# A change to a kernel

A Trainium2 kernel in raw Bass for eight cores. Each change is traced through the code before it is run; then its result is given, and at the end why.

## The inputs

From the reference program:

~~~python
D_MODEL = 1024
BATCH = 8
SEQ = 2048
DEPTH = 1
DEC_BATCH = 32
DEC_SEQ = 1
PAST_LEN = 8192
PAGE_SIZE = 128
D_MIX = D_MODEL
D_ATT = D_MIX // 2
D_SSM = D_MIX - D_ATT
ATT_HEAD_DIM = 64
N_ATT_HEADS = D_ATT // (2 * ATT_HEAD_DIM)
KD = 2 * ATT_HEAD_DIM
V_HEAD_DIM = 2 * ATT_HEAD_DIM
ROT_DIM = ATT_HEAD_DIM // 4
ROPE_THETA = 500000.0
SSM_GROUP = 16
N_SSM_GROUPS = D_SSM // SSM_GROUP
SSM_STATE = 64
D_FF = 2816
CONV_W = 3
Q_BLOCK = 128
NORM_EPS = 1e-6
SUBLN_EPS = 1e-5
NEG_INF = -1e30
D_PROJ = 3 * D_ATT + D_SSM
def setup_inputs(seed: int = 0) -> dict:
    key = jax.random.key(seed)
    ks = jax.random.split(key, 32)
    f32 = jnp.float32
    n_pages = PAST_LEN // PAGE_SIZE
    n_used = DEC_BATCH * n_pages
    n_pool = (n_used * 5 + 3) // 4
    nrm = lambda k, shape, s: jax.random.normal(k, shape, f32) * s
    page_table = jax.random.permutation(ks[0], n_pool)[:n_used].reshape(DEC_BATCH, n_pages).astype(jnp.int32)
    n_idx = jnp.arange(SSM_STATE, dtype=f32)
    return {
        'x_prompt': nrm(ks[1], (BATCH, SEQ, D_MODEL), 1.0),
        'x_sample': nrm(ks[2], (DEC_BATCH, DEC_SEQ, D_MODEL), 1.0),
        'cache_k': nrm(ks[3], (DEPTH, n_pool, PAGE_SIZE, N_ATT_HEADS, KD), 1.0),
        'cache_v': nrm(ks[4], (DEPTH, n_pool, PAGE_SIZE, N_ATT_HEADS, V_HEAD_DIM), 1.0),
        'state_ssm_re': nrm(ks[5], (DEPTH, DEC_BATCH, N_SSM_GROUPS, SSM_STATE), 0.5),
        'state_ssm_im': nrm(ks[6], (DEPTH, DEC_BATCH, N_SSM_GROUPS, SSM_STATE), 0.5),
        'state_conv': nrm(ks[7], (DEPTH, DEC_BATCH, CONV_W - 1, D_FF), 1.0),
        'page_table': page_table,
        'norm_mix': 1.0 + nrm(ks[8], (DEPTH, D_MODEL), 0.02),
        'w_in': nrm(ks[9], (DEPTH, D_MODEL, D_PROJ), D_MODEL ** -0.5),
        'lambda_q1': nrm(ks[10], (DEPTH, ATT_HEAD_DIM), 0.1),
        'lambda_k1': nrm(ks[11], (DEPTH, ATT_HEAD_DIM), 0.1),
        'lambda_q2': nrm(ks[12], (DEPTH, ATT_HEAD_DIM), 0.1),
        'lambda_k2': nrm(ks[13], (DEPTH, ATT_HEAD_DIM), 0.1),
        'subln_g': 1.0 + nrm(ks[14], (DEPTH, V_HEAD_DIM), 0.02),
        'ssm_a_re': -0.5 + nrm(ks[15], (DEPTH, N_SSM_GROUPS, SSM_STATE), 0.01),
        'ssm_a_im': math.pi * n_idx + nrm(ks[16], (DEPTH, N_SSM_GROUPS, SSM_STATE), 0.01),
        'ssm_log_dt': jax.random.uniform(ks[17], (DEPTH, N_SSM_GROUPS), f32, math.log(1e-3), math.log(1e-1)),
        'ssm_b_re': nrm(ks[18], (DEPTH, N_SSM_GROUPS, SSM_STATE, SSM_GROUP), (2.0 * SSM_GROUP) ** -0.5),
        'ssm_b_im': nrm(ks[19], (DEPTH, N_SSM_GROUPS, SSM_STATE, SSM_GROUP), (2.0 * SSM_GROUP) ** -0.5),
        'ssm_c_re': nrm(ks[20], (DEPTH, N_SSM_GROUPS, SSM_GROUP, SSM_STATE), (2.0 * SSM_STATE) ** -0.5),
        'ssm_c_im': nrm(ks[21], (DEPTH, N_SSM_GROUPS, SSM_GROUP, SSM_STATE), (2.0 * SSM_STATE) ** -0.5),
        'ssm_d': nrm(ks[22], (DEPTH, D_SSM), 1.0),
        'w_glu': nrm(ks[23], (DEPTH, D_SSM, D_SSM), D_SSM ** -0.5),
        'w_o': nrm(ks[24], (DEPTH, D_MIX, D_MODEL), D_MIX ** -0.5),
        'norm_ffn': 1.0 + nrm(ks[25], (DEPTH, D_MODEL), 0.02),
        'w_up': nrm(ks[26], (DEPTH, D_MODEL, 2 * D_FF), D_MODEL ** -0.5),
        'conv_w': nrm(ks[27], (DEPTH, CONV_W, D_FF), CONV_W ** -0.5),
        'conv_b': nrm(ks[28], (DEPTH, D_FF), 0.02),
        'w_down': nrm(ks[29], (DEPTH, D_FF, D_MODEL), D_FF ** -0.5),
        'final_norm': 1.0 + nrm(ks[30], (D_MODEL,), 0.02),
    }
~~~

## The kernel

This version passes the check below. Parts that the changes do not touch are left out, as marked.

~~~python
import math
import numpy as np
from contextlib import ExitStack
import concourse.bass as bass
import concourse.mybir as mybir
from concourse.bass_utils import run_bass_kernel_spmd
F32 = mybir.dt.float32
BF16 = mybir.dt.bfloat16
I32 = mybir.dt.int32
ALU = mybir.AluOpType
AF = mybir.ActivationFunctionType
AX = mybir.AxisListType
# ... lines 13 to 19 left out
NFC = DFF // 128
# ... lines 21 to 60 left out
    F = lambda name, shape, dt=F32: g.sb(name, shape, dt, st)
# ... lines 62 to 99 left out
def entry_stage(g):
    pe, dve, act, pool, sp = g.pe, g.dve, g.act, g.pool, g.sp
    with ExitStack() as st:
        F = lambda name, shape, dt=F32: g.sb(name, shape, dt, st)
# ... lines 104 to 125 left out
        bq, bs, cq, cs = g.raws = [at("raw_" + n_, [128, 2, 16, 16], F32, g.top_at + 2048 * k) for k, n_ in enumerate(("bq", "bs", "cq", "cs"))]
# ... lines 127 to 131 left out
        s_ss, s_ms, s_r, s_xb, s_tr, s_hn = (g.sem("e_" + k) for k in ("ss", "ms", "r", "xb", "tr", "hn"))
# ... lines 133 to 151 left out
        def sp_all():
# ... lines 153 to 161 left out
            for p, (c0, n) in enumerate(ORDER_IN):
# ... lines 163 to 173 left out
        def pool_root(p):
            n = rows(p)
            if p:
                pool.wait_ge(s_r, p)
            pool.tensor_scalar(out=rr[:n, p, 1:2], in0=rr[:n, p, 0:1], scalar1=1.0 / D, scalar2=EPS, op0=ALU.mult, op1=ALU.add)._wait_ge(s_ss, p + 1).then_inc(s_ms, 1)
            pool.tensor_tensor(out=rr[:n, p, 2:3], in0=rr[:n, p, 1:2], in1=half[:n, :], op=ALU.pow)._wait_ge(s_ms, p + 1).then_inc(s_r, 1)
        def pool_w(cb):
            pool.dma_start(out=winb[:, cb], in_=g.w_in[cb]).then_inc(s_w[cb], 16)
        def pool_all():
# ... lines 183 to 192 left out
            pool_root(0), pool_root(1)
# ... lines 194 to 199 left out
            for p in range(17):
                if p + 2 < 17:
                    pool_root(p + 2)
# ... lines 203 to 288 left out
        def act_all():
# ... lines 290 to 293 left out
            for p, (c0, n) in enumerate(ORDER_IN):
# ... lines 295 to 329 left out
        def dve_rope(p):
# ... lines 331 to 339 left out
            for t, (a, b) in enumerate(((x1, cs), (x2, sn), (x2, cs), (x1, sn))):
                o.up(dve.tensor_tensor(out=rtmp[:n, t], in0=a, in1=b, op=ALU.mult))
            dve.tensor_tensor(out=x1, in0=rtmp[:n, 0], in1=rtmp[:n, 1], op=ALU.subtract)._wait_ge(o.h, o.n).then_inc(s_rope, 1)
# ... lines 343 to 377 left out
def ssm_columns(g):
    dve, act, sp, od = g.dve, g.act, g.sp, g.own_dve
# ... lines 380 to 411 left out
    def dve_columns():
# ... lines 413 to 420 left out
        t(22, 22, 21, ALU.subtract)
# ... lines 422 to 432 left out
        od.up(dve.tensor_copy(out=cr(8), in_=pwi[:, 1, :]))
# ... lines 434 to 436 left out
        t(11, 8, 0, ALU.mult), t(12, 9, 1, ALU.mult), t(11, 11, 12, ALU.subtract), t(14, 11, 10, ALU.mult)
        t(24, 4, 4, ALU.mult), t(23, 24, 24, ALU.mult), t(25, 23, 23, ALU.mult)
        def cmul(o_re, o_im, a_re, a_im, b_re, b_im, k):
# ... lines 440 to 442 left out
            dve_own(dve.tensor_tensor(out=o_re, in0=m0, in1=m1, op=ALU.subtract))
# ... lines 444 to 453 left out
def ssm_stage(g):
    pe, dve, act, pool, sp = g.pe, g.dve, g.act, g.pool, g.sp
    mixT = g.mixT
    od, op = g.own_dve, g.own_pool
    with ExitStack() as st:
        F = lambda name, shape, dt=F32: g.sb(name, shape, dt, st)
# ... lines 460 to 467 left out
        tA, tB, w_ = (at(n_, [128, 2, 256], F32, sc_at + 2048 * k) for k, n_ in enumerate(("tA", "tB", "w_")))
        yf = [at("yf%d" % j, [128, 512], F32, sc_at + 8192 + 2048 * j) for j in range(2)]
        uA, uB = (at(n_, [128, 2, 256], F32, sc_at + 12288 + 2048 * k) for k, n_ in enumerate(("uA", "uB")))
# ... lines 471 to 496 left out
        py = [g.ps("py%d" % j, [128, 512], F32, st) for j in range(2)]
# ... lines 498 to 580 left out
        def dve_turns(q):
# ... lines 582 to 592 left out
            dve.tensor_tensor(out=et1[:], in0=et1[:], in1=et2[:], op=ALU.subtract)._wait_ge(od.h, od.n).then_inc(s_fr, 1)
# ... lines 594 to 611 left out
        def dve_scan(n):
# ... lines 613 to 624 left out
            od.up(dve.tensor_tensor(out=w_[:, 1, :], in0=tA[:, 1, :], in1=tB[:, 0, :], op=ALU.subtract))
# ... lines 626 to 631 left out
        def pool_turn(n):
# ... lines 633 to 641 left out
            op.up(pool.tensor_tensor(out=hb[j][:, 0, 2:258], in0=uA[:, 0, :], in1=uB[:, 1, :], op=ALU.subtract)._wait_ge(op.h, op.n))
# ... lines 643 to 690 left out
        def dve_samples():
# ... lines 692 to 698 left out
            dve_own(dve.tensor_tensor(out=hs[:, 0, 0], in0=hs[:, 1, 0], in1=hs[:, 2, 0], op=ALU.subtract))
# ... lines 700 to 718 left out
        def pe_gate():
# ... lines 720 to 722 left out
            for k, (co, b) in enumerate(GLU):
# ... lines 724 to 731 left out
        def act_gate():
            act.wait_ge(s_yf, 16)
            act.wait_ge(s_y8, 16)
            for k, (co, b) in enumerate(GLU):
# ... lines 736 to 739 left out
        def dve_gate():
            dve.wait_ge(s_yT, 36 * 16)
            for k, (co, b) in enumerate(GLU):
# ... lines 743 to 748 left out
        def dve_final():
# ... lines 750 to 756 left out
            dve_own(dve.tensor_tensor(out=gl[:, 2, 0, :], in0=gl[:, 1, 0, :], in1=gl[:, 3, 0, :], op=ALU.subtract))
            dve.tensor_tensor(out=gl[:, 2, 1, :], in0=gl[:, 1, 1, :], in1=gl[:, 3, 1, :], op=ALU.add)._wait_ge(od.h, od.n).then_inc(s_hf, 1)
        def pe_all():
            pe_weights()
            pe.wait_ge(s_wB, 8)
            pe_samples_in()
            pe.wait_ge(s_u8, 512)
            pe_in(0), pe_in(1)
            pe_within()
            for n in range(16):
                if 1 <= n < 15:
                    pe_in(n + 1)
                if n == 1:
                    pe_samples_out()
                pe_out(n)
            pe_gate()
        def dve_all():
            dve_matrices()
            dve_samples()
            dve.wait_ge(od.h, od.n)
            dve.wait_ge(s_fr, 2)
            for n in range(17):
                if n in (2, 6):
                    dve_turns(2 + n // 4)
                if n < 16:
                    dve_scan(n)
                if n >= 1:
                    dve_skip(n - 1)
                if n == 2:
                    dve_samples_skip()
            dve_final()
            dve_gate()
        def act_all():
            act_matrices()
            act_weights()
            act_turns(1), act_turns_last(1)
            act_samples()
            for n in range(17):
                if n in (4, 8):
                    act_turns(1 + n // 4), act_turns_last(1 + n // 4)
                if n < 16:
                    act_last(n)
                if n >= 1:
                    act_gelu(n - 1)
                if n == 2:
                    act_samples_gelu()
            act_gate()
        def pool_all():
            pool_load()
            for n in range(16):
                if n % 4 == 0:
                    pool.wait_ge(s_et, 3 * (n // 4) + 3)
                if n == 15:
                    pool.wait_ge(s_pb, 16)
                    for kc in range(4):
                        pool.dma_start(out=wgb[:, kc, :], in_=g.w_glu[kc * 128:(kc + 1) * 128, :]).then_inc(s_win, 16)
                pool_turn(n)
            pool.wait_ge(s_py, 16)
            pool.wait_ge(s_el, 8)
            pool.wait_ge(s_yT, 36 * 16)
            pool.wait_ge(s_h, 16)
            for T in range(4):
                pool_gather_v(g, T), pool_gather_k(g, 16 + T, g.kt)
        sp_load(), sp_out()
        pe_all(), dve_all(), act_all(), pool_all()
        g.stage_end()
def attn_stage(g):
    pe, dve, act, pool, sp = g.pe, g.dve, g.act, g.pool, g.sp
    qT, kT, vA, mixT, idb, idf = g.qT, g.kT, g.vA, g.mixT, g.idb, g.idf
    od, sc = g.own_dve, g.sc
    with ExitStack() as st_:
        F = lambda name, shape, dt=F32: g.sb(name, shape, dt, st_)
        lv = F("lv", [128, 4, 64])
        lam = F("lam", [128, 8])
        gs = F("gs", [128, 128])
        trf = F("trf", [128, 128])
        negm = F("negm", [128, 128], BF16)
        psS = [g.ps("psS%d" % j, [128, 512], F32, st_) for j in range(3)]
        psO = g.ps("psO", [128, 3, 512], F32, st_)
        accO = lambda i: psO[:, i // 3, i % 3 * 129:i % 3 * 129 + 129]
        pmx = g.ps("pmix", [128, 512], F32, st_)
# ... lines 838 to 844 stand in the diff
        ob = F("aob", [128, 4, 128], BF16)
        selt = F("s_sel", [NSC, NSC, 128])
        m0 = F("s_m0", [128, 1])
        kt_, vb_ = g.kt, g.vb
        qbc = [F("s_qbc%d" % j, [128, 512]) for j in range(2)]
        pdz = F("s_pdz", [128, 64, 4, NSC], BF16)
        zz = F("s_zz", [128, 6, 8])
        sself = F("s_self", [NSC, 4, 8])
        prs = F("s_prs", [NSC, 512])
        coef = F("s_coef", [NSC, 2, 8])
        osm = F("s_osm", [NSC, 4, 128])
        vall = F("s_vall", [16, 512])
        sob = F("s_ob", [NSC, 4, 128], BF16)
        assert g.nc.sbuf_base <= g.buf_at, (g.nc.sbuf_base, g.buf_at)
        g.sb("s_bufs", [128, (g.buf_at + 49152 - up32(g.nc.sbuf_base)) // 4], F32, st_)
        osb = [F("osb%d" % j, [128, 8, 129]) for j in range(2)]
        s_par, s_lam, s_lex, s_parok, s_neg = (g.sem("a_" + k) for k in ("par", "lam", "lex", "parok", "neg"))
        s_qk, s_ex, s_av, s_osb = (g.sem("a_" + k) for k in ("qk", "ex", "av", "osb"))
        s_of, s_sq, s_ms, s_rt, s_ob, s_tp, s_mx = (g.sem("a_" + k) for k in ("of", "sq", "ms", "rt", "ob", "tp", "mx"))
        s_sin, s_slf, s_slx = (g.sem("a_" + k) for k in ("sin", "slf", "slx"))
        s_sel = g.sem("a_sel")
        s_vb, s_v = g.v_in, g.v_done
        s_qb = [g.sem("a_qb%d" % j) for j in range(2)]
        s_sx, s_z, s_pz, s_pdz, s_pm = (g.sem("a_" + k) for k in ("sx", "z", "pz", "pdz", "pm"))
        STEPS = [(gi, kb) for gi in range(16) for kb in range(4 * (gi % 4) + 4)]
        last_m = [m for m, (gi, kb) in enumerate(STEPS) if kb == 4 * (gi % 4) + 3]
        ORDER = []
        for s_ in range(NSC):
            for jj in range(16):
# ... lines 874 to 880 stand in the diff
            return od.up(ins)
        def sp_params():
            sp.dma_start(out=trf[:], in_=g.trimask).then_inc(s_neg, 16)
            sp.dma_start(out=lv[:].rearrange("p a b -> p (a b)"), in_=AP(g.lamv.tensor, 0, [[0, 128], [1, 256]])).then_inc(s_par, 16)
            sp.dma_start(out=gs[:], in_=AP(g.gsub.tensor, 0, [[0, 128], [1, 128]])).then_inc(s_par, 16)
            sp.dma_start(out=selt[:], in_=g.selq).then_inc(s_sin, 16)
            sp.dma_start(out=m0[:], in_=g.mask0).then_inc(s_sin, 16)
        def dve_params():
            dve.wait_ge(s_neg, 16)
            dve.tensor_scalar(out=negm[:], in0=trf[:], scalar1=-1.0, scalar2=1e30, op0=ALU.add, op1=ALU.mult).then_inc(s_parok, 1)
            dve.wait_ge(s_par, 32)
            od.up(dve.memset(half[:], -0.5))
            od.up(dve.tensor_scalar(out=gs[:], in0=gs[:], scalar1=1.0 - LAM_INIT, scalar2=None, op0=ALU.mult))
            od.up(dve.tensor_tensor(out=lv[:, 0, :], in0=lv[:, 0, :], in1=lv[:, 1, :], op=ALU.mult))
            od.up(dve.tensor_tensor(out=lv[:, 2, :], in0=lv[:, 2, :], in1=lv[:, 3, :], op=ALU.mult))
            dve_own(dve.reduce_sum(out=lam[:, 1:2], in_=lv[:, 0, :], axis=AX.X))
            dve.reduce_sum(out=lam[:, 2:3], in_=lv[:, 2, :], axis=AX.X).then_inc(s_lam, 1)
            dve.wait_ge(s_lex, 1)
            dve_own(dve.tensor_tensor(out=lam[:, 0:1], in0=lam[:, 1:2], in1=lam[:, 2:3], op=ALU.subtract))
            dve_own(dve.tensor_scalar(out=lam[:, 0:1], in0=lam[:, 0:1], scalar1=LAM_INIT, scalar2=None, op0=ALU.add))
            od.up(dve.memset(coef[:], 0.0))
            dve_own(dve.tensor_tensor(out=prs[:, :], in0=g.qsf[:, :], in1=g.ksf[:, :], op=ALU.mult))
            dve.reduce_sum(out=sself[:, 0, :], in_=prs[:, :].rearrange("p (a d) -> p a d", d=64), axis=AX.X)._wait_ge(od.h, od.n).then_inc(s_slf, 1)
            dve.wait_ge(s_slf, 1)
        def act_params():
            act.activation(out=lam[:, 1:3], in_=lam[:, 1:3], func=AF.Exp)._wait_ge(s_lam, 1).then_inc(s_lex, 1)
            act.activation(out=sself[:, 1, :], in_=sself[:, 0, :], func=AF.Exp, scale=0.125)._wait_ge(s_slf, 1).then_inc(s_slx, 1)
        def pool_params():
            pool.memset(pdz[:], 0.0).then_inc(s_pm, 1)
        def pool_sample(kind, s_, jj):
            T = 16 * s_ + jj
            if kind == "k":
                if T + 4 < 64:
                    pool_gather_k(g, T + 4, kt_)
            else:
                if jj == 0 and s_:
                    pool.memset(pdz[:, :, :, s_ - 1], 0.0)._wait_ge(s_v, 16 * s_).then_inc(s_pm, 1)
                if T + 4 < 64:
                    pool_gather_v(g, T + 4)
        def sp_samples():
            for s_ in range(1, NSC):
                if s_ == 3:
                    sp.wait_ge(g.k_prod, 32)
                sp.dma_start(out=qbc[s_ % 2][:], in_=AP(g.qscr.tensor, s_ * 512, [[0, 128], [1, 512]])).then_inc(s_qb[s_ % 2], 16)
        def dve_sample(kind, s_, jj):
            T = 16 * s_ + jj
            if kind == "k":
                if jj == 0:
                    dve.wait_ge(s_pdz, s_)
                dve_key(g, T, kt_, qbc[s_ % 2], s_qb[s_ % 2], 16 * ((s_ - 1) // 2 + 1))
            elif jj == 0:
                z4 = lambda r: zz[:, r, :].rearrange("p (h c) -> p h c", c=2)
                sc4 = sc[:].rearrange("p t (h c) -> p t h c", c=2)
                dve.wait_ge(s_sx, s_ + 1)
                dve_own(dve.reduce_sum(out=zz[:, 0, :], in_=sc[:].rearrange("p t a -> p a t"), axis=AX.X))
                dve.wait_ge(s_pz, 2 * s_ + 1)
                dve.scalar_tensor_tensor(out=zz[:, 0, :], in0=pz[:, 0:8], scalar=m0[:, 0:1], in1=zz[:, 0, :], op0=ALU.mult, op1=ALU.add)._wait_ge(od.h, od.n).then_inc(s_z, 1)
                od.up(dve.reciprocal(out=zz[:, 1, :], in_=pz[:, 8:16])._wait_ge(s_pz, 2 * s_ + 2))
                dve_own(dve.tensor_scalar(out=zz[:, 2, :], in0=zz[:, 1, :], scalar1=lam[:, 0:1], scalar2=None, op0=ALU.mult))
                for r_ in range(2):
                    dve_own(dve.scalar_tensor_tensor(out=coef[:, r_, :], in0=zz[0:NSC, 1 + r_, :], scalar=idf[0:NSC, s_:s_ + 1], in1=coef[:, r_, :], op0=ALU.mult, op1=ALU.add))
                od.up(dve.tensor_tensor(out=sc4[:, :, :, 0], in0=sc4[:, :, :, 0], in1=z4(1)[:, :, 0].unsqueeze(1).to_broadcast([128, 64, 4]), op=ALU.mult))
                od.up(dve.tensor_tensor(out=sc4[:, :, :, 1], in0=sc4[:, :, :, 1], in1=z4(2)[:, :, 1].unsqueeze(1).to_broadcast([128, 64, 4]), op=ALU.mult))
                dve.wait_ge(s_pm, 1)
                dve.tensor_tensor(out=pdz[:, :, :, s_], in0=sc4[:, :, :, 0], in1=sc4[:, :, :, 1], op=ALU.subtract)._wait_ge(od.h, od.n).then_inc(s_pdz, 1)
        def act_sample(kind, s_, jj):
            if kind == "v" and jj == 0:
                act.activation(out=sc[:], in_=sc[:], func=AF.Exp, scale=0.125)._wait_ge(g.k_red, 16 * (s_ + 1)).then_inc(s_sx, 1)
        def pe_sample(m, kind, s_, jj):
            if kind == "k":
# ... lines 951 to 957 stand in the diff
                pe.matmul(pz[:, 0:8], lhsT=selt[:, s_, :], rhs=sself[:, 1, :], start=True, stop=True).then_inc(s_pz, 1)
                pe.wait_ge(s_z, s_ + 1)
                pe.matmul(pz[:, 8:16], lhsT=g.ones_f[:, :], rhs=zz[:, 0, :], start=True, stop=True).then_inc(s_pz, 1)
                pe.wait_ge(s_pdz, s_ + 1)
                pe.wait_ge(s_pm, s_ + 1)
            pe.wait_ge(s_vb[T % 4], 16 * (T // 4 + 1))
            for t4 in range(4):
                m = pe.matmul(pso[:, :], lhsT=pdz[:, jj * 4 + t4].rearrange("p h s -> p (h s)"), rhs=vb_[T % 4][:, t4, :],
                              start=(T == 0 and t4 == 0), stop=(T == 63 and t4 == 3))
            m.then_inc(s_v, 1)
        def pe_pick():
            pe.wait_ge(s_sel, 1)
            for h in range(4):
                m = pe.matmul(pso[0:NSC, h * 128:(h + 1) * 128], lhsT=idf[0:16, NSC * h:NSC * h + NSC], rhs=vall[:, h * 128:(h + 1) * 128],
                              start=True, stop=True)
            m.then_inc(s_sel, 1)
        def pe_qk(m):
            gi, kb = STEPS[m]
            h, QB = gi // 4, gi % 4
            o = kb - 4 * QB
            qlo = max(o, 0) * 128
            if m:
                pe.wait_ge(s_ex, max(2 * m - 1, 1))
            for c in range(2):
                a = pe.matmul(psS[(2 * m + c) % 3][:, qlo:512], lhsT=kT[64 * c:64 * c + 64, h, kb * 128:(kb + 1) * 128],
                              rhs=qT[64 * c:64 * c + 64, h, QB * 512 + qlo:QB * 512 + 512], start=True, stop=(o < 0))
                if o < 0:
                    a.then_inc(s_qk, 1)
            if o >= 0:
                for c in range(2):
                    pe.matmul(psS[(2 * m + c) % 3][:, qlo:qlo + 128], lhsT=idb[:, :], rhs=negm[:, :], start=False, stop=True).then_inc(s_qk, 1)
        def pe_av(m):
            gi, kb = STEPS[m]
            h, QB = gi // 4, gi % 4
            for c in range(2):
                pe.wait_ge(s_ex, 2 * m + c + 1)
                for qt in range(max(kb - 4 * QB, 0), 4):
                    i = 2 * qt + c
                    first = kb == 0 and i in (0, 4, 6)
                    if first and gi:
                        pe.wait_ge(s_osb, 3 * (gi - 1) + i // 3 + 1)
                    a = pe.matmul(accO(i), lhsT=eE[(2 * m + c) % 4][:, qt * 128:(qt + 1) * 128], rhs=vA[:, kb, h, :],
                                  start=first, stop=(kb == 4 * QB + qt), skip_group_check=True)
                a.then_inc(s_av, 1)
        def pe_prompt():
            pe_qk(0)
# ... lines 1004 to 1014 stand in the diff
            elif k == 1:
                pe_turn(15, ob, 128)
            elif k == 3:
                pe_turn(16, sob, NSC)
        def pe_turn(x, src, n):
            pe.wait_ge(s_ob, x + 1)
            if x:
                pe.wait_ge(s_mx, x)
            for qt in range(4):
                t = pe.transpose(out=ptp[:, n * qt:n * qt + n], in_=src[:, qt, :], identity=idb[:n, :n])
            t.then_inc(s_tp, 1)
        def act_out(gi, b):
            n = 387 if b < 2 else 258
            act.wait_ge(s_av, 2 * last_m[gi] + (-3, 0, 2)[b])
            if gi >= 2:
                act.wait_ge(s_of, gi - 1)
            act.activation(out=osb[gi % 2][:, 3 * b:3 * b + n // 129, :].rearrange("p a b -> p (a b)"), in_=psO[:, b, 0:n], func=AF.Copy).then_inc(s_osb, 1)
# ... lines 1032 to 1039 stand in the diff
                        act.wait_ge(s_av, i - 3)
                    act.activation(out=eE[i % 4][:, qlo:512], in_=psS[i % 3][:, qlo:512], func=AF.Exp, scale=0.125)._wait_ge(s_qk, i + 1).then_inc(s_ex, 1)
                if m - 1 in last_m:
# ... lines 1043 to 1054 stand in the diff
                act_squares(16, osm, NSC)
            elif k == 2:
                act.activation(out=mixT[:, 0:4, SEQ:NCOL], in_=ptp[:, 0:16].rearrange("p (h s) -> p h s", s=NSC), func=AF.Copy)._wait_ge(s_tp, 17).then_inc(s_mx, 1)
        def act_squares(x, src, n):
            act.wait_ge(s_of, x + 1)
            for qt in range(4):
                if x or qt:
                    act.wait_ge(s_sq, 4 * x + qt)
                act.activation(out=junk[:n, :], in_=src[:, qt, :], func=AF.Square, accum_out=ss[:n, 0, qt:qt + 1]).then_inc(s_sq, 1)
        def act_store(x):
            h, QB = x // 4, x % 4
            act.activation(out=mixT[:, h, QB * 512:QB * 512 + 512], in_=ptp[:, :], func=AF.Copy)._wait_ge(s_tp, x + 1).then_inc(s_mx, 1)
        def pool_root(x, n):
            pool.tensor_tensor(out=ss[:n, 2, :], in0=ss[:n, 1, :], in1=half[:n, :], op=ALU.pow)._wait_ge(s_ms, x + 1).then_inc(s_rt, 1)
        def dve_mean(x, n):
            if x:
                dve.wait_ge(s_rt, x)
            dve.tensor_scalar(out=ss[:n, 1, :], in0=ss[:n, 0, :], scalar1=1.0 / 128, scalar2=SUBLN_EPS, op0=ALU.mult, op1=ALU.add)._wait_ge(s_sq, 4 * x + 4).then_inc(s_ms, 1)
        def dve_scale(x, src, o_, n):
            if x:
                dve.wait_ge(s_tp, x)
            dve.wait_ge(s_rt, x + 1)
            for qt in range(4):
                i_ = dve.scalar_tensor_tensor(out=o_[:, qt, :], in0=src[:, qt, :], scalar=ss[:n, 2, qt:qt + 1], in1=gs[:n, :], op0=ALU.mult, op1=ALU.mult)
                i_.then_inc(s_ob, 1) if qt == 3 else od.up(i_)
# ... lines 1080 to 1103 stand in the diff
            cB = coef[:, 1, :].rearrange("p (h c) -> p h c", c=2)
            pd4 = sself[:, 2, :].rearrange("p (h c) -> p h c", c=2)
            dve.wait_ge(s_v, 16 * NSC)
            dve.wait_ge(s_pdz, NSC)
            od.up(dve.tensor_tensor(out=pd4[:, :, 0], in0=e4[:, :, 0], in1=cA[:, :, 0], op=ALU.mult))
            od.up(dve.tensor_tensor(out=pd4[:, :, 1], in0=e4[:, :, 1], in1=cB[:, :, 1], op=ALU.mult))
            dve_own(dve.tensor_tensor(out=pd4[:, :, 0], in0=pd4[:, :, 0], in1=pd4[:, :, 1], op=ALU.subtract))
            dve.tensor_copy(out=vall[:, :], in_=pso[:, :]).then_inc(s_sel, 1)
            dve_mean(15, 128)
        def dve_end(k):
            if k == 1:
                dve_mean(16, NSC)
            elif k == 2:
# ... lines 1117 to 1123 stand in the diff
            for h in range(4):
                i_ = dve.scalar_tensor_tensor(out=osm[:, h, :], in0=g.vS[:, h * 128:(h + 1) * 128], scalar=pd4[:, h, 0:1], in1=pso[0:NSC, h * 128:(h + 1) * 128], op0=ALU.mult, op1=ALU.add)
# ... lines 1126 to 1135 stand in the diff
        dve_params(), dve_prompt()
        act_params(), act_prompt()
        pool_params(), pool_prompt()
        pe.wait_ge(s_sin, 32)
        pe.wait_ge(s_parok, 1)
        pe_prompt()
        g.pe_end, g.dve_end, g.act_end, g.mix_done, g.sums_out = pe_end, dve_end, act_end, s_mx, s_osb
        g.att_top = g.nc.sbuf_base
def out_stage(g):
    pe, dve, act, pool, sp, idb, idf = g.pe, g.dve, g.act, g.pool, g.sp, g.idb, g.idf
    od = g.own_dve
    UBLK = [(0, 410), (410, 410), (820, 410), (1230, 410), (1640, 412)]
    STEPS = [(fc, b, c0, nb) for fc in range(NFC) for b, (c0, nb) in enumerate(UBLK)]
    with ExitStack() as st:
        F = lambda name, shape, dt=F32: g.sb(name, shape, dt, st)
        hn2T_at = up32(g.nc.sbuf_base)
        hn2T = F("hn2T", [128, 8, NCOL + 2], BF16)
        mT_at = up32(g.nc.sbuf_base)
        mT = F("mT", [128, NFC, NCOL], BF16)
        wup = [[F("wup%d%d" % (h, j), [128, 8, 256], BF16) for j in range(2)] for h in range(2)]
        cbuf = [F("cbuf%d" % j, [128, 412]) for j in range(3)]
        assert g.nc.sbuf_base >= g.att_top, (g.nc.sbuf_base, g.att_top)
        gfx = F("gfx", [128, D])
        cvw = F("f_cvw", [128, 3, NFC])
        cvb = F("f_cvb", [128, NFC])
        rs = F("rs2", [128, 17, 4])
        bufT = F("bufT", [128, NFC, 8])
        aend = F("aend", [128, NFC, 6])
        at = lambda name, shape, dt, off: g.nc.alloc_sbuf_tensor_at(name, shape, dt, offset=off)
        wob = g.wob
        wdb = at("wdb", [128, NFC, D], BF16, g.low_at)
        gfn = at("gfn", [128, D], F32, g.low_at + 45056)
        NX = 6
        assert mT_at + 4096 <= g.buf_at and g.buf_at + 4096 * NX <= mT_at + 90272
        xt = [at("oxt%d" % j, [128, D], F32, g.buf_at + 4096 * j) for j in range(NX)]
        xb = [at("oxb%d" % j, [128, D], BF16, mT_at + 2048 * j) for j in range(2)]
        dx = [at("dxt%d" % j, [128, D], F32, hn2T_at + 4096 * j) for j in range(3)]
        jk = at("djunk", [128, D], BF16, hn2T_at + 4096 * 3)
        px = [g.ps("opx%d" % j, [128, 2, 512], F32, st) for j in range(2)]
        ptr = [g.ps("optr%d" % j, [128, 8, 128], BF16, st) for j in range(2)]
        pa3 = g.ps("fpa2", [128, 512], F32, st)
        pa = [px[0][:, 0, :], px[0][:, 1, :], pa3[:, :]]
        pg = [px[1][:, 0, :], px[1][:, 1, :]]
        mixT = g.mixT
        s_wob, s_par = g.s_wob, g.sem("o_par")
        s_xt = g.rows_in + [(g.sem("o_xt%d" % j), 0) for j in range(3)]
        s_st = g.rows_out + [(g.sem("o_st%d" % j), 0) for j in range(3)]
        def wait_in(e, i):
            h, n = s_xt[i % NX]
            e.wait_ge(h, n + 16 * (i // NX + 1))
        def wait_out(e, i):
            h, n = s_st[i % NX]
            e.wait_ge(h, n + 16 * (i // NX + 1))
        s_px, s_x, s_sq, s_rt, s_xb, s_tr, s_hn = (g.sem("o_" + k) for k in ("px", "x", "sq", "rt", "xb", "tr", "hn"))
        s_w = [g.sem("u_w%d" % j) for j in range(2)]
        s_pa, s_pg, s_cv, s_tap, s_sl, s_mT, s_end, s_out = (g.sem("u_" + k) for k in ("pa", "pg", "cv", "tap", "sl", "mT", "end", "out"))
        s_wdb, s_gfn, s_px2, s_x2, s_sq2, s_rt2, s_yn = (g.sem("d_" + k) for k in ("wdb", "gfn", "px", "x", "sq", "rt", "yn"))
        s_dx = [g.sem("d_xt%d" % j) for j in range(3)]
        s_y = [g.sem("d_y%d" % j) for j in range(3)]
        def sp_mix():
            sp.dma_start(out=gfx[:], in_=AP(g.nffn.tensor, 0, [[0, 128], [1, D]])).then_inc(s_par, 16)
            sp.dma_start(out=cvw[:], in_=g.convw).then_inc(s_par, 16)
            sp.dma_start(out=cvb[:], in_=g.convb).then_inc(s_par, 16)
            sp.dma_start(out=bufT[:], in_=g.sconv).then_inc(s_par, 16)
            def load(i):
                c0, n = TILES[i]
                if i >= NX:
                    sp.wait_ge(s_xb, i - NX + 1)
                    wait_out(sp, i - NX)
                sp.dma_start(out=xt[i % NX][:n, :], in_=g.xp[c0:c0 + n, :] if i < 16 else g.xs).then_inc(s_xt[i % NX][0], 16)
            sp.wait_ge(g.k_red, 64)
            for i in range(NX):
                load(i)
            for i, (c0, n) in enumerate(TILES):
                sp.wait_ge(s_x, i + 1)
                sp.dma_start(out=g.xscr[c0:c0 + n, :], in_=xt[i % NX][:n, :]).then_inc(s_st[i % NX][0], 16)
                if NX <= i + 4 < 17:
                    load(i + 4)
        def pe_mix():
            pe.wait_ge(s_wob, 128)
# ... lines 1216 to 1258 left out
        def act_mix():
            act.wait_ge(g.s_id, 5)
            for i, (c0, n) in enumerate(TILES):
# ... lines 1262 to 1281 left out
        def pe_up():
            for x, (fc, b, c0, nb) in enumerate(STEPS):
# ... lines 1284 to 1300 left out
        def act_up():
            act.wait_ge(s_par, 64)
            for x in range(len(STEPS) + 1):
                if x < len(STEPS):
                    fc, b, c0, nb = STEPS[x]
# ... lines 1306 to 1311 left out
                if x:
                    n1 = STEPS[x - 1][3]
                    act.activation(out=cbuf[(x - 1) % 3][:, :n1], in_=cbuf[(x - 1) % 3][:, :n1], func=AF.Silu)._wait_ge(s_tap, x).then_inc(s_sl, 1)
        def dve_up():
            for i in range(17 - NX, 17):
                wait_out(dve, i)
            for x in range(len(STEPS) + 1):
                if x < len(STEPS):
                    fc, b, c0, nb = STEPS[x]
# ... lines 1321 to 1333 left out
                if x:
                    f1, b1, c1, n1 = STEPS[x - 1]
                    dve.wait_ge(s_pg, x)
                    dve.tensor_tensor(out=mT[:, f1, c1:c1 + n1], in0=cbuf[(x - 1) % 3][:, :n1], in1=pg[(x - 1) % 2][:, :n1], op=ALU.mult)._wait_ge(s_sl, x).then_inc(s_mT, 1)
        def sp_down():
            sp.wait_ge(s_pg, len(STEPS))
# ... lines 1340 to 1349 left out
            for i, (c0, n) in enumerate(TILES):
# ... lines 1351 to 1357 left out
        def pe_down():
            pe.wait_ge(s_wdb, 16 * NFC)
            pe.wait_ge(s_mT, len(STEPS))
            for i, (c0, n) in enumerate(TILES):
# ... lines 1362 to 1367 left out
        def act_down():
            for i, (c0, n) in enumerate(TILES):
# ... lines 1370 to 1373 left out
        def dve_down():
            dve.wait_ge(s_gfn, 16)
            for i, (c0, n) in enumerate(TILES):
# ... lines 1377 to 1387 left out
def build_program(n_pool, stages=99):
# ... lines 1389 to 1391 left out
    with ExitStack() as es:
# ... lines 1393 to 1457 left out
        for k, v in enumerate((EPS, SUBLN_EPS, PI / 2)):
# ... lines 1459 to 1550 left out
def make_in_maps(inp, cores, dev_pool=None):
# ... lines 1552 to 1554 left out
    for c in cores:
# ... lines 1556 to 1565 left out
        maps.append(m)
# ... lines 1567 to 1589 left out
~~~

## The check

Each version is built for the chip and then run in the instruction-level simulator with its race detector on. The run must end, and the outputs must be finite and agree with the reference within bounds. A version can fail by a data race, a semaphore race, a deadlock, NaN or inf, wrong values, a read of memory that it has not written, or a refusal by the build. The simulator fills memory that was never written with NaN and refuses most reads of bytes that still belong to an earlier tile.

## Change 1, to the kernel above

~~~diff
--- before.py
+++ after.py
@@ -838,7 +838,7 @@
         pso = g.ps("s_pso", [16, 512], F32, st_)
         ptp, pz = pmx.bitcast(BF16)[:, 0:512], pmx[:, 256:272]
         eE = [F("eE%d" % j, [128, 512], BF16) for j in range(4)]
-        t1, t2, of = F("at1", [128, 4, 128]), F("at2", [128, 4, 128]), F("aof", [128, 4, 128])
+        t2, of_ = F("at2", [128, 4, 128]), [F("aof%d" % j, [128, 4, 128]) for j in range(2)]
         junk = F("ajunk", [128, 128], BF16)
         rz, ss = F("arz", [128, 4, 2]), F("ass", [128, 4, 4])
         half = F("ahalf", [128, 4])
@@ -874,7 +874,9 @@
                 ORDER.append(("v", s_, jj))
                 if s_ + 1 < NSC:
                     ORDER.append(("k", s_ + 1, jj))
-        slot_of = {k * len(STEPS) // len(ORDER): x for k, x in enumerate(ORDER)}
+        slot_of = {m: [] for m in range(len(STEPS))}
+        for k, x in enumerate(ORDER):
+            slot_of[k * 152 // 96 if k < 96 else 152 + (k - 96) // 2].append(x)
         def dve_own(ins):
             if od.n:
                 ins._wait_ge(od.h, od.n)
@@ -951,7 +953,7 @@
                 return
             T = 16 * s_ + jj
             if jj == 0:
-                turned = sum(l + 5 < m for l in last_m)
+                turned = sum(l + 8 < m for l in last_m)
                 if turned:
                     pe.wait_ge(s_mx, turned)
                 pe.wait_ge(s_slx, 1)
@@ -1004,11 +1006,11 @@
             for m in range(len(STEPS)):
                 if m + 1 < len(STEPS):
                     pe_qk(m + 1)
-                if m in slot_of:
-                    pe_sample(m, *slot_of[m])
+                for x in slot_of[m]:
+                    pe_sample(m, *x)
                 pe_av(m)
-                if m - 5 in last_m:
-                    pe_turn(last_m.index(m - 5), ob, 128)
+                if m - 8 in last_m:
+                    pe_turn(last_m.index(m - 8), ob, 128)
         def pe_end(k):
             if k == 0:
                 pe_pick()
@@ -1032,8 +1034,8 @@
         def act_prompt():
             for m, (gi, kb) in enumerate(STEPS):
                 qlo = max(kb - 4 * (gi % 4), 0) * 128
-                if m in slot_of:
-                    act_sample(*slot_of[m])
+                for x in slot_of[m]:
+                    act_sample(*x)
                 for c in range(2):
                     i = 2 * m + c
                     if i >= 4:
@@ -1043,12 +1045,12 @@
                     act_out(gi - 1, 2)
                 if m in last_m:
                     act_out(gi, 0), act_out(gi, 1)
-                if m - 3 in last_m:
-                    act_squares(last_m.index(m - 3), of, 128)
-                if m - 6 in last_m:
-                    act_store(last_m.index(m - 6))
+                if m - 4 in last_m:
+                    act_squares(last_m.index(m - 4), of_[last_m.index(m - 4) % 2], 128)
+                if m - 9 in last_m:
+                    act_store(last_m.index(m - 9))
             act_out(15, 2)
-            act_squares(15, of, 128)
+            act_squares(15, of_[1], 128)
         def act_end(k):
             if k == 0:
                 act_store(15)
@@ -1080,24 +1082,25 @@
         def dve_combine(gi):
             o_ = osb[gi % 2][:].rearrange("p (q c) e -> p q c e", c=2)
             row = lambda c: rz[:, :, c].unsqueeze(2).to_broadcast([128, 4, 128])
+            t1 = of_[gi % 2]
             dve.wait_ge(s_osb, 3 * gi + 3)
+            if gi >= 2:
+                dve.wait_ge(s_ob, gi - 1)
             dve_own(dve.reciprocal(out=rz[:, :, :], in_=o_[:, :, :, 128]))
             dve_own(dve.tensor_scalar(out=rz[:, :, 1], in0=rz[:, :, 1], scalar1=lam[:, 0:1], scalar2=None, op0=ALU.mult))
             od.up(dve.tensor_tensor(out=t1[:], in0=o_[:, :, 0, 0:128], in1=row(0), op=ALU.mult))
             dve_own(dve.tensor_tensor(out=t2[:], in0=o_[:, :, 1, 0:128], in1=row(1), op=ALU.mult))
-            if gi:
-                dve.wait_ge(s_ob, gi)
-            dve.tensor_tensor(out=of[:], in0=t1[:], in1=t2[:], op=ALU.subtract)._wait_ge(od.h, od.n).then_inc(s_of, 1)
+            dve.tensor_tensor(out=t1[:], in0=t1[:], in1=t2[:], op=ALU.subtract)._wait_ge(od.h, od.n).then_inc(s_of, 1)
         def dve_prompt():
             for m in range(len(STEPS)):
-                if m in slot_of:
-                    dve_sample(*slot_of[m])
+                for x in slot_of[m]:
+                    dve_sample(*x)
                 if m - 1 in last_m:
                     dve_combine(last_m.index(m - 1))
-                if m - 3 in last_m:
-                    dve_mean(last_m.index(m - 3), 128)
-                if m - 4 in last_m:
-                    dve_scale(last_m.index(m - 4), of, ob, 128)
+                if m - 5 in last_m:
+                    dve_mean(last_m.index(m - 5), 128)
+                if m - 7 in last_m:
+                    dve_scale(last_m.index(m - 7), of_[last_m.index(m - 7) % 2], ob, 128)
             dve_combine(15)
             e4 = sself[:, 1, :].rearrange("p (h c) -> p h c", c=2)
             cA = coef[:, 0, :].rearrange("p (h c) -> p h c", c=2)
@@ -1117,7 +1120,7 @@
                 dve_scale(16, osm, sob, NSC)
             if k:
                 return
-            dve_scale(15, of, ob, 128)
+            dve_scale(15, of_[1], ob, 128)
             pd4 = sself[:, 2, :].rearrange("p (h c) -> p h c", c=2)
             dve.wait_ge(od.h, od.n)
             dve.wait_ge(s_sel, 2)
@@ -1126,10 +1129,10 @@
                 i_.then_inc(s_of, 1) if h == 3 else od.up(i_)
         def pool_prompt():
             for m in range(len(STEPS)):
-                if m in slot_of:
-                    pool_sample(*slot_of[m])
-                if m - 3 in last_m:
-                    pool_root(last_m.index(m - 3), 128)
+                for x in slot_of[m]:
+                    pool_sample(*x)
+                if m - 5 in last_m:
+                    pool_root(last_m.index(m - 5), 128)
             pool_root(15, 128)
             pool_root(16, NSC)
         sp_params(), sp_samples()
~~~

### Trace

1. Hunks, in order.
 - `t1, t2, of` become `t2` and `of_` (two `[128, 4, 128]` F32 buffers).
 - `slot_of` becomes a list per step, with `k * 152 // 96`, then two items a step.
 - `turned` uses `l + 8`. It guards `pz` and `ptp`, which share `pmx`.
 - `pe_prompt` turns at `m - 8`.
 - `act_prompt` does squares at `m - 4` from `of_[x % 2]` and the store at `m - 9`.
 - `dve_combine` works in `of_[gi % 2]` and waits `s_ob >= gi - 1` where it waited `s_ob >= gi`.
 - `dve_prompt` does mean at `m - 5` and scale at `m - 7`; `pool_prompt` does root at `m - 5`.
 - The end calls name `of_[1]`.

2. Space and names. Before there were three buffers of 2048 bytes per partition; now there are `at2`, `aof0` and `aof1`, again 6144 bytes. `t1` is a local alias of `of_[gi % 2]`, written by the first multiply before the in-place subtract, which waits `od`. Group 15 uses `of_[1]`, since 15 % 2 = 1. This closes.

3. Slots. `make`-side constants give four samples a core (32 / 8). STEPS has 4 * (4+8+12+16) = 160 entries. ORDER has 64 "v" and 48 "k" items, alternating for the first 96. Item 0 is at m=0, item 95 at 95*152//96 = 150, items 96 and 97 at 152, and item 111 at 159. Every item has a step, and order is kept. The "v", jj=0 items are at k = 0, 32, 64, 96, so m = 0, 50, 101, 152.

4. Does a sample write `pz` while `ptp` is still being read? `last_m` is 3, 11, 23, 39, 43, 51, 63, 79, 83, 91, 103, 119, 123, 131, 143, 159. At m=50, `l + 8 < 50` counts 4, so PE waits `s_mx >= 4`; ACT's store(3) is at 39+9 = 48. At m=101 it counts 10, and store(9) is at 100. At m=152 it counts 15, with turn(14) at PE step 151 and store(14) at ACT step 152, after exponentials whose `pe_qk(152)` PE issued in step 151. No cycle: scale(14) is at DVE step 150 and root(14) at Pool step 148. In the other direction, `pe.wait_ge(s_pdz, s_ + 1)` holds PE until DVE has read `pz`. Both directions close.

5. Does `of_[gi % 2]` get overwritten too early? combine(5) writes `of_[1]`, last read by squares(3) and scale(3). It waits `s_ob >= 4`, meaning scale(3) has finished, and scale(3) needs `s_rt >= 4`, hence mean(3), hence all of squares(3). scale(3) stands at DVE step 46 and combine(5) at 52, so the wait can be met. Over two groups the smallest distance is 12, and scale at +7 always precedes. Closed.

6. What else did the old `dve.wait_ge(s_ob, gi)` order? `ss` has one copy. `act_squares(x, ...)` writes `accum_out=ss[:n, 0, qt:qt + 1]`, and `dve_mean(x, n)` reads `in0=ss[:n, 0, :]`. Its producer wait, `_wait_ge(s_sq, 4 * x + 4)`, orders write before read. The reverse, that squares(x+1) follows mean(x), previously came through `s_of >= x + 2`: combine(x+1) raised it only after `s_ob >= x + 1`, and so after scale(x) and mean(x). The new wait reaches only scale(x-1).

7. Does DVE queue order replace it? With a gap of 8 (groups 0 and 1): mean(0) is at 3+5 = 8, combine(1) at 11+1 = 12. scale(0) at 10 also stands between them, waiting `s_rt >= 1`, which Pool raises after mean(0). Closed for such groups. With a gap of 4 (groups 3 and 4, last steps 39 and 43): combine(4) is at 44 and mean(3) at 39+5 = 44. In `dve_prompt` the `m - 1` test comes before the `m - 5` test, so combine(4) is issued first and raises `s_of` to 5 while mean(3) is still behind it in the queue.

8. What then holds squares(4)? It is at ACT step 43+4 = 47. Its waits are `act.wait_ge(s_of, 5)`, met by combine(4), and `act.wait_ge(s_sq, 16)`, met by squares(3) on ACT itself. Neither names mean(3), whose completion is `s_ms` = 4. The first square then writes `ss[:, 0, 0]`, which mean(3) reads.

9. Is there another path from mean(3) to ACT step 47? ACT's waits in steps 44 to 47 are `s_qk`, `s_av`, and in act_out(4, 2) `s_of >= 3`. store(3), which would carry scale(3), is at 48; the next `act_sample` wait on `g.k_red` is at 50. PE must have reached pe_qk(47), issued in its step 46, and pe_av up to step 45. turn(3), which waits `s_ob >= 4`, is PE step 47 after pe_av(47). turn(2) at 31 is too early.

10. A path through Pool? root(3) waits `s_ms >= 4` at Pool step 44, after that step's sample. Gathers issued later start with T=15's item at step 47 (15*19//6), which fetches T=19, needed by PE only at step 60. PE through step 46 uses T up to 14, fetched by T=10's item at step 31. PE's "k" items return without acting. So no path carries mean(3) to squares(4).

11. Do the same groups recur? Last steps 79/83 give combine(8) and mean(7) both at 84, with squares(8) at 87; 119/123 give 124 and 127. ACT's sample waits at 101 and 152 fall outside both windows. The same gap is there twice more.

12. Remaining `ss` rows. Row 1: mean(4) waits `s_rt >= 4`, so root(3) has read it. Row 2: root(4) waits `s_ms >= 5`; mean(4) is at 48, behind scale(3) at 46. `osb` keeps its `s_of >= gi - 1` wait in `act_out`. `ob` keeps `s_tp >= x` in `dve_scale`. These hold.

13. Weighing: no wait cycle, space loss or unwritten read was found. The deciding point is `ss[:, 0, :]`, read by DVE in mean(3) and rewritten by ACT in squares(4). The Trainium skill's architecture page says that engines are independent processors which synchronize only through semaphores. By timing, the read will usually come first, so values may well be right, but no semaphore orders the pair on any schedule. The forecast is a race report on `ss` at the first four-step group.

Verdict before the run: it fails with a data race (chance of passing: 9 in 100).

### Result

The version failed with a data race.

~~~text
RaceCondition: Single-core race (core 0)
WRITE(ass) without proper synchronization with prior op READ(ass) which is DVE instruction #537, but this WRITE is only synchronized with DVE instructions through #536.
Prior Instruction I-3291 : DVE TensorScalarPtr wait:S[a_sq]>=16 out=[dt.float32@ass_set+4:[[16, 128], [1, 4]]] in=[dt.float32@ass_set:[[16, 128], [1, 4]], 0.0078125, 0.00001] op0=AluOpType.mult reverse0=False op1=AluOpType.add reverse1=False apply_transpose=False is_tensor_scalar_addr=False is_scalar_tensor_tensor=False is_tensor_tensor_scan=False negate_second_output=False  update:S[a_ms]++1
Current Instruction I-3849 : ACT Activation out=[dt.bfloat16@ajunk_set:[[128, 128], [1, 128]], dt.float32@ass_set:[[16, 128], [1, 1]]] in=[dt.float32@aof0_set:[[512, 128], [1, 128]], 0, 1, 0] func=ActivationFunctionType.Square  update:S[a_sq]++1
~~~

## Trying a fix

Steps 6 to 8 found this fault. DVE instruction #537, waiting `a_sq` >= 16, is mean(3); ACT's I-3849 is the first square of group 4, reading `aof0`. Its `s_of` wait covers DVE only through #536, combine(4). ACT must also wait for `s_ms`.

~~~diff
--- before.py
+++ after.py
@@ -1060,4 +1060,6 @@
         def act_squares(x, src, n):
             act.wait_ge(s_of, x + 1)
+            if x:
+                act.wait_ge(s_ms, x)
             for qt in range(4):
                 if x or qt:
~~~

mean(x-1) raises `s_ms` to x, so every squares(x), 16 included, follows the read of row 0. The new risk is a wait cycle: at the four-step gaps ACT steps 47, 87 and 127 wait for means at DVE steps 44, 84 and 124, which need only earlier ACT steps. mean(x) follows the new wait through `s_sq`, so no semaphore race arises. No buffer is added; a fault hidden in the left-out lines remains possible. Chance of passing: 91 in 100.

The patched version passed the check.

The run confirms that `act.wait_ge(s_ms, x)` with the rest of change 1 passes the check; the patched version was not run on a chip. It cures the fault, and the same line covers the pairs at 84/87 and 124/127. It gives up only ACT's freedom to start squares(x) before mean(x-1) ends, and every line of the change stays. That a wait cycle would be absent was argued before the run, and the run ended.

## Why change 1 failed

A write must be ordered after an earlier read of the same bytes by another engine; the race report gives this rule. In the passing kernel `dve.wait_ge(s_ob, gi)`, with the mean at `m - 3`, supplied that order. The change loosened that wait and also moved the mean to `m - 5`, which at a four-step gap puts mean(3) behind combine(4) in the DVE queue. On a chip the hazard is real: the Trainium skill's architecture page says engines run in parallel and meet only through semaphores. If ACT got ahead, mean(3) would read group 4's sum; not run.

The trace in hindsight. The forecast was right, by the right cause. Steps 6 to 9 decided it.

Step 10 is false in "Gathers issued later start with T=15's item at step 47": item 29, a "k" item, gives 29 * 152 // 96 = 45 and gathers K for T=34. PE returns on "k" items, so its conclusion stands.

Step 13 is false in "the first four-step group": that is group 0; the reported pair is at group 4, the second.

The result settles the ordering doubt for groups 3 and 4. The pairs at 84 and 124 are not named in the report, but the patched version orders them by the same wait, and it passed. Step 10 took what the gathers signal from left-out lines (`pool_gather_v`, `pool_gather_k`); the report bears its conclusion out for groups 3 and 4.

To carry over. When a buffer is doubled and its reuse wait is loosened by one turn, check each single-copy buffer that the old wait also protected, such as the statistics tile `ss`, at the shortest gap between turns. Where the reader of such a buffer also moves to a later step, check that it still stands before the instruction whose semaphore lets the next writer go.
